# A change to a kernel

A Trainium2 kernel in raw Bass. Each change is traced through the code before it is run; then its result is given, and at the end why.

## The inputs

From the reference program:

~~~python
D_MODEL = 1024
BATCH = 1
SEQ = 128
DEPTH = 2
DEC_BATCH = 1
DEC_SEQ = 256
PAST_LEN = 128
GRID_W = 64
N_HEADS = 8
QK_NOPE = 64
QK_ROPE = 32
QK_DIM = QK_NOPE + QK_ROPE
V_DIM = 64
Q_LORA = 384
KV_LORA = 256
ROPE_THETA = 10000.0
Q_BLOCK = 128
LRU_WIDTH = 1024
LRU_BLOCKS = 8
LRU_BW = LRU_WIDTH // LRU_BLOCKS
CONV_W = 4
LRU_C = 8.0
FF_HIDDEN = -(-8 * D_MODEL // (3 * 256)) * 256
N_MOD = 6
EPS = 1e-6
OFF_KV = Q_LORA
OFF_KR = OFF_KV + KV_LORA
OFF_LX = OFF_KR + QK_ROPE
OFF_LG = OFF_LX + LRU_WIDTH
OFF_MG = OFF_LG + LRU_WIDTH
IN_COLS = OFF_MG + 2 * D_MODEL
kernel_name = "hybrid_mla_rglru_diffusion_step"
~~~

The reference program's inputs, by name, type and shape:

~~~text
x_prompt: float32 [1, 128, 1024]
x_sample: float32 [1, 256, 1024]
cache_ckv: float32 [1, 2, 128, 256]
cache_krope: float32 [1, 2, 128, 32]
state_lru_fwd: float32 [1, 2, 1024]
state_lru_bwd: float32 [1, 2, 1024]
c: float32 [1, 1024]
c_ctx: float32 [1024]
w_mod: float32 [2, 1024, 6144]
b_mod: float32 [2, 6144]
g_pre_mix: float32 [2, 1024]
g_post_mix: float32 [2, 1024]
g_pre_ffn: float32 [2, 1024]
g_post_ffn: float32 [2, 1024]
w_in: float32 [2, 1024, 4768]
g_q: float32 [2, 384]
w_q_up: float32 [2, 384, 768]
g_kv: float32 [2, 256]
w_kv_up: float32 [2, 256, 1024]
w_o_mla: float32 [2, 512, 1024]
conv_w: float32 [2, 4, 1024]
conv_b: float32 [2, 1024]
w_rg: float32 [2, 2, 8, 128, 128]
b_rg: float32 [2, 2, 1024]
w_ig: float32 [2, 2, 8, 128, 128]
b_ig: float32 [2, 2, 1024]
lru_lambda: float32 [2, 2, 1024]
w_o_lru: float32 [2, 1024, 1024]
w_out: float32 [2, 1024, 1024]
w_ffn_in: float32 [2, 1024, 5632]
w_ffn_out: float32 [2, 2816, 1024]
~~~

## The kernel

This version passes the check below. Parts that the changes do not touch are left out, as marked.

~~~python
from contextlib import ExitStack
import numpy as np
import concourse.bass as bass
from concourse import mybir
P = 128
D = 1024
DEPTH = 2
PAST = 128
HEADS = 8
NOPE, ROPE, VD = 64, 32, 64
QK = NOPE + ROPE
QL, KVL = 384, 256
LRU = 1024
FF = 2816
NMOD = 6
GRID_W = 64
EPS = 1e-6
TP, TS = 128, 256
T = TP + TS
TK = T + PAST
C = D // P
# ... lines 22 to 31 left out
FR = mybir.dt.float32r
# ... lines 33 to 36 left out
GROUPS = ((0, slice(0, TP)), (1, slice(TP, T)))
# ... lines 38 to 52 left out
EARLY = 4
# ... lines 54 to 63 left out
        self.job, self.kc, self.cols, self.split, self.parts = job, kc, cols, split, parts
def plan_loads():
    loads = []
    def mod(r, quarters):
# ... lines 68 to 70 left out
        if (job, i) in SUM_AT:
            r, k = SUM_AT[job, i]
            loads.append(Load(("sum", r), 1, 1024, False, [("rows", "w_mod", k, 1, r * 512, 1024, 0)]))
    def w(job, name, c0, cols=512, chunks=(2, 2, 2, 2), second=None, gates_after=None):
# ... lines 75 to 139 left out
class Steps:
    def __init__(self, sem, known):
        self.sem, self.known = sem, known
        self.layer, self.count, self.labels = 0, 1, {}
    def begin_layer(self, l):
        self.layer = l
    def step(self, *label, by=1, layer=None):
        self.count += by
        if label:
            self.also(*label, layer=layer)
        return self.sem, by
    def value(self, l, *label):
        return self.known[l, *label] if self.known and l >= 0 else 1
    def also(self, *label, layer=None):
        layer = self.layer if layer is None else layer
        assert (layer, *label) not in self.labels, label
        self.labels[layer, *label] = self.count
def program(nc, A, plan):
    new_plan = {}
    with ExitStack() as ctx:
# ... lines 160 to 174 left out
        hh = nc.alloc_sbuf_tensor_at("act_high", [P, C, T], FR, offset=act_at)
        hl = nc.alloc_sbuf_tensor_at("act_low", [P, C, T], FR, offset=act_at + C * T * 4)
# ... lines 177 to 181 left out
        ident = sb("ident", [P, P])
# ... lines 183 to 193 left out
        mod = sb("mod", [P, NMOD * C, 2])
        scale1 = sb("scale1", [P, C, 2])
        scale2 = sb("scale2", [P, C, 2])
# ... lines 197 to 226 left out
        def region(name, at, shape, dt=F):
# ... lines 228 to 260 left out
        ytok = ybuf[:, :, :].rearrange("p c t -> p (c t)").rearrange("p (a d) -> p a d", d=D)
        gain_mix = region("gain_mix", REGION - 2 * D * 4, [P, 2, D])
        gain_ffn = nc.alloc_sbuf_tensor_at("gain_ffn", [P, 2, D], F, offset=act_at + C * T * 4)
        ROWS = {which: [nc.alloc_sbuf_tensor_at(f"{name}_{which}", [P, 2, P], F, offset=at + 1024 * i)
# ... lines 265 to 270 left out
        EARLY_ROWS = [region(f"early_{name}", 36 * TB + 8 * D + 1024 * i, [P, 2, P])
# ... lines 272 to 283 left out
        vector_done = steps("vector_done")
# ... lines 285 to 291 left out
        PE, AC, VE, GP = tensor_done, scalar_done, vector_done, gpsimd_done
# ... lines 293 to 302 left out
        def in_layer(l):
            def at(s, *label, prev=False):
                return s.sem, s.value(l - 1 if prev else l, *label)
            return at
# ... lines 307 to 348 left out
        def turn_bank(job, c):
            return bank(f"{job}_b", (2, 3, 0, 1, 2, 3, 2, 3)[c])
# ... lines 351 to 367 left out
        def _(sp):
            sp.dma_start(cache_c[0:C, 0:P], A["c_ctx"].rearrange("(n p) -> n p", p=P)).then_inc(start_load, 16)
            sp.dma_start(cache_c[C:2 * C, 0:P], A["c"].rearrange("b (n p) -> (b n) p", p=P)).then_inc(start_load, 16)
            sp.dma_start(ident[:, :], A["ident"]).then_inc(start_load, 16)
# ... lines 372 to 381 left out
            for l in range(DEPTH):
# ... lines 383 to 385 left out
                def vector_rows(l):
                    if l > 0:
                        sp.wait_ge(*in_layer(l - 1)(PE, "par"))
                        sp.sem_inc(sync_passed, 1)
                    for dst, rows in ((rows_a, ROWS_A), (rows_b, ROWS_B)):
                        for name, (r0, k) in rows.items():
                            src = A[name]
                            if name.startswith("state"):
                                src = src[0:1, l:l + 1, :].rearrange("b a (n p) -> (b a n) p", p=P)
                            elif len(src.shape) == 3:
                                src = src[l:l + 1, :, :].rearrange("a w (n p) -> (a w n) p", p=P)
                            else:
                                src = src[l:l + 1, :].rearrange("a (n p) -> (a n) p", p=P)
                            sp.dma_start(dst[r0:r0 + k, :], src).then_inc(*rows_full.step(by=16))
                    rows_full.also("all", layer=l)
                def gain_inputs(which):
                    sp.wait_ge(*(at(PE, "scores", 23) if which == "mix" else at(PE, "fi10", 3)))
                    sp.sem_inc(sync_passed, 1)
                    r0 = GAINS[which][0]
                    bias = A["b_mod"][l:l + 1, 512 * r0:512 * r0 + D]
                    post = A["g_post_mix" if which == "mix" else "g_post_ffn"][l:l + 1, :]
# ... lines 407 to 412 left out
                def early_inputs():
                    sp.wait_ge(*at(VE, "y", "mix", 0, 1))
                    sp.sem_inc(sync_passed, 1)
                    bias = A["b_mod"][l + 1:l + 2, 512 * EARLY:512 * EARLY + D]
# ... lines 417 to 476 left out
                for n, load in enumerate(LOADS):
# ... lines 478 to 515 left out
                    layer = l + 1 if load.job[0] == "sum" and load.job[1] not in GAINS["ffn"] else l
                    for part in load.parts:
                        if part[0] == "rows":
                            _, name, k0, kc, c0, cols, o = part
                            dst = slot[:, 0:load.kc * load.cols].rearrange("p (k n) -> p k n", n=load.cols)
                            src = A[name][layer:layer + 1, k0 * P:(k0 + kc) * P, c0:c0 + cols]
                            sp.dma_start(dst[:, :, o:o + cols], src.rearrange("a (k p) n -> p (a k) n", p=P)
                                         ).then_inc(*full.step(by=16))
                        else:
                            _, name, d, n0, o = part
                            dst = slot[:, o:o + 256].rearrange("p (n e) -> p n e", e=P)
                            src = A[name][l:l + 1, d, n0:n0 + 2, :, :]
                            sp.dma_start(dst, src.rearrange("a n k e -> k (a n) e")).then_inc(*full.step(by=16))
                    full.also("load", n)
            for a in TILES:
                for h in range(2):
                    half = slice(512 * h, 512 * h + 512)
                    sp.wait_ge(*in_layer(DEPTH - 1)(VE, "x", "ffn", a, h))
                    if a == 0:
                        dst = A["y_prompt"].rearrange("b t d -> (b t) d")[:, half]
                    else:
                        dst = A["y_sample"][0:1, P * (a - 1):P * a, half].rearrange("b p d -> (b p) d")
                    sp.dma_start(dst, x[:, a, half]).then_inc(end_store, 16)
# ... lines 539 to 541 left out
        def _(gp):
# ... lines 543 to 552 left out
            for l in range(DEPTH):
                at = in_layer(l)
# ... lines 555 to 569 left out
                query_prompt(1)
                key_turned(6)
                key_turned(7)
        @block.tensor
        def _(pe):
            def first_turned(at, c, tiles, label):
                for a in tiles:
                    pe.wait_ge(*at(AC, "diag", a))
                    ins = nc.tensor.matmul(turn_bank("fo", c)[:, P * a:P * a + P], x[:, a, P * c:P * c + P], rstd[:, P * a:P * a + P],
                                           start=True, stop=True)
# ... lines 580 to 586 stand in the diff
            pe.sem_inc(PE.sem, 1)
            pe.wait_ge(start_load, 16 * 3)
            nc.tensor.transpose(ps[7][:, 0:2 * C], cache_c[0:2 * C, 0:P], ident[0:2 * C, 0:2 * C]).then_inc(start_pe, 2)
            pe.wait_ge(start_gp, 7)
            pe.wait_ge(start_ac, 1)
            for l in range(DEPTH):
                at = in_layer(l)
                for own_steps in (PE,):
                    own_steps.begin_layer(l)
                def banks_free(job):
                    for (s, *label), prev in reads_before(job):
                        pe.wait_ge(*at(s, *label, prev=prev))
                def split_job(job, high, low, ready=None, ready_high=None, groups=None, after=None, between=None, bank_free=None):
                    if bank_free is None:
                        banks_free(job)
                    loads = of_job(job)
                    k = 0
                    total = sum(LOADS[n].kc for n in loads)
                    for i, n in enumerate(loads):
                        load = LOADS[n]
                        s = SIDX[n] % SPL
                        pe.wait_ge(*at(AC, "high", n))
                        view = [w[:, 0:load.kc * load.cols].rearrange("p (k n) -> p k n", n=load.cols) for w in (wh[s], wl[s])]
                        for kk in range(load.kc):
                            gs = groups or [slice(g * P, g * P + P) for g in range(load.cols // P)]
                            if ready is not None:
                                pe.wait_ge(*at(*ready_high, k))
                            for g, cols in enumerate(gs):
                                if k == 0 and bank_free is not None:
                                    pe.wait_ge(*at(*bank_free, g))
                                nc.tensor.matmul(bank(job, g)[:, 0:T], view[0][:, kk, cols], high[:, k, :], start=k == 0, stop=False)
                            if kk == 0:
                                pe.wait_ge(*at(VE, "low", n))
                            if ready is not None:
                                pe.wait_ge(*at(*ready, k))
                            for g, cols in enumerate(gs):
                                o = bank(job, g)[:, 0:T]
                                nc.tensor.matmul(o, view[0][:, kk, cols], low[:, k, :], start=False, stop=False)
                                ins = nc.tensor.matmul(o, view[1][:, kk, cols], high[:, k, :], start=False,
                                                       stop=k == total - 1)
                                if k == total - 1:
                                    ins.then_inc(*PE.step(job, g))
                                elif kk == load.kc - 1 and g == len(gs) - 1:
                                    ins.then_inc(*PE.step())
                                if kk == load.kc - 1 and g == len(gs) - 1:
                                    PE.also("used", n)
                                if between is not None:
                                    between(len(gs) * k + g, len(gs) * total)
                            k += 1
                        if job in HOSTED and i in (0, 2):
                            mod_products(HOSTED[job], job, (0, 1) if i == 0 else (2, 3))
                        if after is not None and i in after:
                            after[i]()
                def mod_products(r, job, quarters):
                    for i in quarters:
                        n = of_job(("mod", r))[i]
                        if not runs(l, "mod", r):
                            PE.also("used", n)
# ... lines 645 to 654 left out
                def mod_fold(r):
                    if not runs(l, "mod", r):
# ... lines 657 to 684 left out
                def next_turned():
                    pe.wait_ge(*at(VE, "next_rows"))
                    nc.tensor.transpose(bank("fo_b", 3)[:, P:2 * P], next_rows[:, :], ident[:, :]).then_inc(*PE.step("next_turned"))
                def late_sums_out():
                    row_sums(bank("fo_b", 2)[:, T:512], LATE).then_inc(*PE.step("late_sums"))
                def late_rows_turned():
                    pe.wait_ge(*at(VE, "late_rows"))
                    nc.tensor.transpose(bank("fo_b", 3)[:, T:512], late_rows[:, :], ident[:, :]).then_inc(*PE.step("late_turned"))
                def gain_sums(which, job):
                    o = bank(f"{job}_b", 2)
                    if which == "mix":
                        pe.wait_ge(*at(VE, "partial", 5))
                        pe.wait_ge(*at(VE, "mix", 7))
                        for i, r in enumerate(GAINS[which]):
# ... lines 699 to 702 left out
                    else:
                        pe.wait_ge(*at(VE, "summed", 10))
                        for i, r in enumerate(GAINS[which]):
# ... lines 706 to 711 left out
                def token_job(job, high, low, ready, after, begin_b, behind_first=None):
# ... lines 713 to 715 left out
                    def products(a, h, i):
# ... lines 717 to 719 left out
                        toks = slice(P * a, P * a + P)
                        o = token_bank(job, a, h)[:, :]
                        for kk in range(2):
                            k = 2 * i + kk
                            nc.tensor.matmul(o, high[:, k, toks], view[0][:, kk, :], start=k == 0, stop=False)
                            nc.tensor.matmul(o, high[:, k, toks], view[1][:, kk, :], start=False, stop=False)
                            ins = nc.tensor.matmul(o, low[:, k, toks], view[0][:, kk, :], start=False, stop=k == 2 * pairs - 1)
                        return ins
                    for i in range(pairs - 2):
                        pe.wait_ge(*at(VE, "low", loads[2 * i]))
                        pe.wait_ge(*at(VE, ready, 2 * i + 1))
# ... lines 731 to 744 left out
                        if i in after:
                            after[i]()
                    for a in TILES:
                        for h in range(2):
                            for i in (pairs - 2, pairs - 1):
                                pe.wait_ge(*at(VE, ready, 2 * i + 1))
                                pe.wait_ge(*at(VE, "low", loads[2 * i + h]))
                                ins = products(a, h, i)
                            ins.then_inc(*PE.step(job, a, h))
                            if (a, h) == (TILES[0], 1) and behind_first is not None:
                                behind_first()
                            if a == TILES[-1]:
                                for i in (pairs - 2, pairs - 1):
                                    PE.also("used", loads[2 * i + h])
                def turn_first(lp, pre, job):
# ... lines 760 to 765 stand in the diff
                    for a in (1, 2):
# ... lines 767 to 782 stand in the diff
                        for c in places.get(i, ()):
                            turn_next(lp, pre, job, c)
                    return between
                def first_product(half, i):
                    r = FIRST[half][i]
                    pe.wait_ge(start_mod[r], 16)
                    if half == 1:
                        pe.wait_ge(*at(AC, "moved", 2 + i))
                    o = ps[(2, 4)[half] + i]
                    for k in range(C):
                        q = (k + r) % 4
# ... lines 794 to 796 left out
                def first_fold(half, i):
                    r = FIRST[half][i]
                    pe.wait_ge(start_fold, 16)
                    pe.wait_ge(*at(VE, "first", r))
                    for g in range(4):
                        ins = nc.tensor.matmul(ps[(1, 4)[half]][:, 8 * i + 2 * g:8 * i + 2 * g + 2],
# ... lines 803 to 813 left out
                if l == 0:
                    for a in range(3):
# ... lines 816 to 818 left out
                        for c in range(4):
                            first_turned(at, c, (a,), "turned" if a == 2 else f"turned{a}")
                    pe.wait_ge(*at(rows_full, "all"))
                    nc.tensor.transpose(ps[0][:, 0:NA], rows_a[0:NA, :], ident[0:NA, 0:NA])
                    nc.tensor.transpose(ps[0][:, NA:NA + NB], rows_b[0:NB, :], ident[0:NB, 0:NB]).then_inc(*PE.step("par"))
                    first_fold(0, 0)
                    def late_turned(c):
                        pe.wait_ge(*at(AC, "moved", (c - 4, c - 2)[c > 5]))
                        first_turned(at, c, range(3), "turned")
                    late_turned(4)
                    first_product(0, 1)
                    late_turned(5)
                    first_fold(0, 1)
                    late_turned(6)
# ... lines 833 to 839 stand in the diff
                    j = c % 2
                    s = SIDX[n] % SPL
                    pe.wait_ge(*at(VE, "low", n))
                    banks_free(f"gate{c}")
                    pe.wait_ge(*at(VE, "xc_low", c))
                    for q in range(4):
                        cols = slice(256 * q + P * j, 256 * q + P * j + P)
                        o = bank(f"gate{c}", q)[:, 0:T]
                        nc.tensor.matmul(o, wh[s][:, cols], xch[:, c % 2, :], start=True, stop=False)
                        nc.tensor.matmul(o, wh[s][:, cols], xcl[:, c % 2, :], start=False, stop=False)
                        nc.tensor.matmul(o, wl[s][:, cols], xch[:, c % 2, :], start=False, stop=True
                                         ).then_inc(*PE.step("gate", c, q))
                    if j == 1:
                        PE.also("used", n)
                def gates_between(b, places):
                    def between(i, count):
                        if i in places:
                            gate_block(4 * b + places.index(i))
                    return between
                def once(at_product, do):
                    def between(i, count):
                        if i == at_product:
                            do()
                    return between
# ... lines 864 to 871 left out
                def keys():
# ... lines 873 to 876 left out
                    for k in range(KC):
                        nc.tensor.transpose(bank("small", 0)[:, k * P:k * P + P], cache_c[:, k * P:k * P + P], ident[:, :])
                    nc.tensor.transpose(bank("small", 1)[:, 0:P], cache_k[:, :, :].rearrange("p q r -> p (q r)"), ident[:, :]
                                        ).then_inc(*PE.step("cache"))
                    tail = slice(P - ROPE, P)
# ... lines 882 to 884 left out
                def rows_out():
# ... lines 886 to 890 left out
                    for k in range(KC):
                        nc.tensor.transpose(bank("outs", 0)[:, k * P:k * P + P], qkv[:, QC + k, 0:TP], ident[:, :])
                    nc.tensor.transpose(bank("outs", 1)[:, 0:P], qkv[:, QC + KC, 0:TP], ident[:, :])
                    nc.tensor.transpose(bank("outs", 2)[0:2 * C, 0:P], hst[:, :, :].rearrange("p d c -> p (d c)"), ident[:, :]
                                        ).then_inc(*PE.step("outs"))
                    if l + 1 < DEPTH:
                        pe.wait_ge(*in_layer(l + 1)(rows_full, "all"))
                        nc.tensor.transpose(bank("outs", 3)[:, 0:NA], rows_a[0:NA, :], ident[0:NA, 0:NA])
                        nc.tensor.transpose(bank("outs", 3)[:, NA:NA + NB], rows_b[0:NB, :], ident[0:NB, 0:NB]
                                            ).then_inc(*PE.step("par_next"))
                split_job("qk", hh, hl, between=gates_between(0, (5, 11, 17, 23)))
                split_job("kr", hh, hl, groups=[slice(0, P), slice(160 - P, 160)])
                split_job("gg0", hh, hl)
                split_job("gg1", hh, hl, between=gates_between(1, (5, 11, 17, 23)))
                split_job("m2a", hh, hl, between=once(15, latent_norms))
                split_job("m2b", hh, hl)
                split_job("m1a", hh, hl, between=once(20, keys))
                split_job("m1b", hh, hl, between=once(20, rows_out))
# ... lines 909 to 987 left out
                def turn(s):
# ... lines 989 to 992 left out
                    for k in range(n):
                        ins = nc.tensor.transpose(bank("attn", 2)[:, k * P:k * P + P],
                                                  sq[s % 2][:, k * P:k * P + P], ident[:, :])
                    ins.then_inc(*PE.step("turn", s))
                def values(s):
# ... lines 998 to 1001 left out
                    for j, k in enumerate(tiles):
                        for e in (s, s + 1):
                            h, q = head_tile(e)
                            half = slice(64 * (h % 2), 64 * (h % 2) + 64)
                            ins = nc.tensor.matmul(bank("attn", 3)[half, q * P:q * P + P], vv[:, k, h * VD:h * VD + VD],
                                                   sq[2 + e % 2][:, j * P:j * P + P], start=j == 0, stop=j == len(tiles) - 1)
                    ins.then_inc(*PE.step("values", s + 1))
                    PE.also("values", s)
# ... lines 1010 to 1015 left out
                def merged_first():
                    loads = of_job("om0")
                    def products(g, k):
# ... lines 1019 to 1022 left out
                        cols = slice(P * g, P * g + P)
# ... lines 1024 to 1045 left out
                    PE.also("used", loads[1])
                def attention_steps(first):
                    start = 0 if first else 4
                    def between(i, count):
# ... lines 1050 to 1052 left out
                            n, count = i - start, count - start - (0 if first else 3)
                            steps = 11 if first else 12
                            if n < count and (n + 1) * steps // count > n * steps // count:
                                attention_step(first + n * steps // count)
                    return between
                split_job("ol0", hh, hl, ready=(VE, "lru_low"), ready_high=(AC, "lru_high"), between=attention_steps(0))
                attention_step(12)
                split_job("ol1", hh, hl, between=attention_steps(13), bank_free=(VE, "mix_lru"))
                merged_first()
                split_job("om1", oh, ol)
                token_job("wo", hh, hl, "mix_low", {0: lambda: gain_sums("mix", "wo")} if l == 0 else {}, lambda: pe.wait_ge(*at(VE, "mix", 5)))
# ... lines 1064 to 1070 stand in the diff
                    if l + 1 < DEPTH:
                        next_sums()
                token_job("fo", hidh, hidl, "hid_low", {2: output_sums, **({4: next_turned, 8: late_sums_out} if l + 1 < DEPTH else {})},
                          lambda: banks_free("fo_b"), late_rows_turned if l + 1 < DEPTH else None)
                if l + 1 < DEPTH:
                    turn_first(l + 1, "mix", "fo")
        @block.scalar
        def _(ac):
            ac.wait_ge(start_pe, 2)
            ac.wait_ge(start_gp, 7)
# ... lines 1081 to 1085 left out
            for l in range(DEPTH):
                at = in_layer(l)
                for own_steps in (AC,):
                    own_steps.begin_layer(l)
                def highs(job, i, ahead=0, layer=l):
                    upto = layer * len(SPLIT) + SIDX[of_job(job)[i]] + ahead
                    while made[0] <= upto:
                        lm, m = divmod(made[0], len(SPLIT))
                        n = SPLIT[m]
                        atm = in_layer(lm)
                        ac.wait_ge(*atm(raw_full[m % RAW], "load", n))
                        ac.wait_ge(*atm(PE, "used", SPLIT[m - SPL], prev=m < SPL))
                        for high, w in pieces(LOADS[n], wh[m % SPL], raw[m % RAW]):
                            nc.scalar.activation(high, w, ACT.Copy).then_inc(*AC.step())
                        AC.also("high", n, layer=lm)
                        made[0] += 1
                def square(src, col, *label, layer=l):
                    if used[0] >= 3:
                        ac.wait_ge(AC.sem, used[1][-3])
                    nc.scalar.activation(squares_out[used[0] % 3], src, ACT.Square, accum_out=ss[:, col:col + 1]
# ... lines 1106 to 1108 left out
                def sum_bias(col, bias):
                    ac.wait_ge(*last(l, AC))
                    nc.scalar.activation(ss[:, bias:bias + 1], ss[:, col:col + 1], ACT.Identity, scale=1.0 / D, bias=epsc[:, 0:1]
                                         ).then_inc(*AC.step())
                def root(col, bias, out, *label, layer=l):
                    ac.wait_ge(*last(l, AC))
                    nc.scalar.activation(ss[:, out:out + 1], ss[:, col:col + 1], ACT.Ln, scale=1.0 / D, bias=ss[:, bias:bias + 1]
                                         ).then_inc(*AC.step())
                    ac.wait_ge(*last(l, AC))
                    nc.scalar.activation(ss[:, out:out + 1], ss[:, out:out + 1], ACT.Exp, scale=-0.5).then_inc(*AC.step(*label, layer=layer))
                def y_square(job, post, a, h):
                    ac.wait_ge(*at(PE, job, a, h))
                    square(token_bank(job, a, h)[:, :], 2 * a + h, "ysq", post, a, h)
                    if h == 0:
                        sum_bias(2 * a, 12 + a)
                    else:
                        root(2 * a + 1, 12 + a, 18 + a, "y_root", post, a)
                def x_square(ready, pre, lp, a, h):
                    if ready is not None:
                        ac.wait_ge(*ready)
                    by_vector = a == 0 and ready is not None
# ... lines 1130 to 1133 left out
                    else:
                        if by_vector:
                            ac.wait_ge(*in_layer(lp)(VE, "first_half", pre))
                        root(7 + 2 * a, 15 + a, 21 + a, "x_root", pre, a, layer=lp)
                        if ready is None:
                            ac.wait_ge(*last(l, AC))
                            nc.scalar.activation(rstd[:, P * a:P * a + P], ident[:, :], ACT.Copy, scale=ss[:, 21 + a:22 + a]
                                                 ).then_inc(*AC.step("diag", a))
                def seam(job, post, pre, lp, next_job):
                    def y(a, h):
                        y_square(job, post, a, h)
                    def xs(a, h):
                        if pre is not None:
                            x_square(at(VE, "x", post, a, h), pre, lp, a, h)
                    for a, h in ((1, 0), (1, 1)):
                        y(a, h)
                    xs(1, 0)
                    xs(1, 1)
                    y(2, 0)
                    y(2, 1)
                    xs(2, 0)
                    y(0, 0)
                    xs(2, 1)
                    y(0, 1)
# ... lines 1158 to 1170 stand in the diff
                    nc.scalar.activation(dst[:, :], src[:, 0:T], ACT.Ln, scale=1.0 / n, bias=epsc[:, 0:1]
                                         ).then_inc(*AC.step("rs", which))
                    ac.wait_ge(*last(l, AC))
                    nc.scalar.activation(dst[:, :], dst[:, :], ACT.Exp, scale=-0.5).then_inc(*AC.step("rstd", which))
                def make_high(dst, src, label, *out):
                    ac.wait_ge(*label)
                    nc.scalar.activation(dst, src, ACT.Copy).then_inc(*AC.step(*out))
                if l == 0:
                    nc.scalar.preload_act_table_set(EXP_LN)
                    ac.wait_ge(start_load, 16 * 3)
                    for a in range(3):
                        ac.wait_ge(start_x[min(a, 1)], 16)
                        for h in range(2):
                            x_square(None, "mix", 0, a, h)
                    for c in range(6):
                        if c == 5:
                            highs("lx0", 0)
                        ac.wait_ge(*at(PE, "turned", "mix", c))
                        nc.scalar.activation(qkv[:, c, :], turn_bank("fo", c)[:, 0:T], ACT.Copy).then_inc(*AC.step("moved", c))
                    act_highs("mix", 0, "lx0", {1: 1, 3: 2, 5: 3})
                ac.wait_ge(*at(VE, "abslam"))
                nc.scalar.activation(lam[0][:, :], lam[1][:, :], ACT.Exp, scale=-1.0).then_inc(*AC.step("explam"))
                highs("lx1", 0)
                ac.wait_ge(*at(VE, "onelam"))
                nc.scalar.activation(lam[1][:, :], lam[2][:, :], ACT.Ln).then_inc(*AC.step("lnlam"))
                highs("lx1", 3)
                def conv_centre(b):
                    for c in range(4 * b, 4 * b + 4):
                        ac.wait_ge(*at(PE, f"lx{b}", c % 4))
                        nc.scalar.activation(xc[:, c, :], bank(f"lx{b}", c % 4)[:, 0:T], ACT.Identity,
                                             scale=par_col("conv_w", 2 * C + c), bias=par_col("conv_b", c)
                                             ).then_inc(*AC.step("conv", c))
                conv_centre(0)
                highs("qk", 0)
                make_high(xch[:, 0, :], xc[:, 0, :], at(VE, "conv", 0), "xc_high", 0)
                highs("gates0", 0)
                make_high(xch[:, 1, :], xc[:, 1, :], at(VE, "conv", 1), "xc_high", 1)
                highs("qk", 1)
                conv_centre(1)
                highs("qk", 2)
# ... lines 1211 to 1213 left out
                def lru_gates(b, after):
                    for j in range(4):
# ... lines 1216 to 1218 left out
                        for q in range(4):
                            ac.wait_ge(*at(PE, "gate", c, q))
                            dst = (r_ if q < 2 else i_)[:, q % 2, j, :]
                            nc.scalar.activation(dst, bank(f"gate{c}", q)[:, 0:T], ACT.Sigmoid,
                                                 bias=par_col("b_rg" if q < 2 else "b_ig", C * (q % 2) + c)
                                                 ).then_inc(*AC.step())
                        AC.also("gate", c)
                        ac.wait_ge(*last(l, AC))
                        for d in range(2):
                            nc.scalar.activation(tau[:, d, j, :], r_[:, d, j, :], ACT.Tanh,
                                                 scale=decay[:, C * d + c:C * d + c + 1]).then_inc(*AC.step())
                        AC.also("tau", c)
                        if c + 2 < (6, 8)[b]:
                            gate_input_high(c + 2)
                        highs(*after[j])
                def lru_coefficients(b, after):
# ... lines 1235 to 1237 left out
                    for e in range(len(order) + 2):
                        if e < len(order):
# ... lines 1240 to 1244 left out
                            nc.scalar.activation(t[e % 2][:, :], r_[:, d, j, :], ACT.Exp, scale=ndecay2[:, k:k + 1]).then_inc(*AC.step())
                            nc.scalar.activation(r_[:, d, j, :], r_[:, d, j, :], ACT.Exp, scale=ndecay[:, k:k + 1]
                                                 ).then_inc(*AC.step("a", c, d))
                        if e >= 2 and e % 2 == 0:
# ... lines 1249 to 1251 left out
                            nc.scalar.activation(tau[:, :, j, :], tau[:, :, j, :], ACT.Ln, bias=epsc[:, 1:2]).then_inc(*AC.step())
                            ac.wait_ge(*last(l, AC))
                            nc.scalar.activation(tau[:, :, j, :], tau[:, :, j, :], ACT.Exp, scale=0.5).then_inc(*AC.step("root", c))
# ... lines 1255 to 1262 left out
                def latents(c):
# ... lines 1264 to 1267 left out
                    nc.scalar.activation(qkv[:, c, :], bank(job, b)[:, 0:T], ACT.Copy).then_inc(*AC.step("qkv", c))
# ... lines 1269 to 1273 left out
                for c in range(4):
                    ac.wait_ge(*at(PE, "gg0", c))
                    nc.scalar.activation(ybuf[:, c, :], bank("gg0", c)[:, 0:T], ACT.Copy).then_inc(*AC.step("gate_input", c))
# ... lines 1277 to 1302 left out
                for k in range(KC):
                    nc.scalar.activation(ch[:, k, T:TK], bank("small", 0)[:, k * P:k * P + P], ACT.Copy).then_inc(*AC.step())
# ... lines 1305 to 1309 left out
                nc.scalar.activation(out_c[:, :], bank("outs", 0)[:, 0:KVL], ACT.Copy).then_inc(*AC.step())
                nc.scalar.activation(out_k[:, :], bank("outs", 1)[:, P - ROPE:P], ACT.Copy).then_inc(*AC.step())
                nc.scalar.activation(out_h[:, :], bank("outs", 2)[0:2 * C, 0:P], ACT.Copy).then_inc(*AC.step("outs"))
# ... lines 1313 to 1321 left out
                for j in range(2):
                    for g in range(3):
                        ac.wait_ge(*at(PE, "qn", 3 * j + g))
                        if g < 2:
                            for e in range(2):
                                nc.scalar.activation(qt(4 * j + 2 * g + e)[0:NOPE, :], bank(f"qn{j}", g)[NOPE * e:NOPE * e + NOPE, 0:T],
                                                     ACT.Copy, scale=SCALE).then_inc(*AC.step())
# ... lines 1329 to 1344 left out
                for g in range(4):
                    ac.wait_ge(*at(PE, "vv", g))
                    nc.scalar.activation(vv[:, g, :], bank("vv", g)[:, :], ACT.Copy).then_inc(*AC.step("vv", g))
                highs("ol0", 1)
                def turned(s):
# ... lines 1350 to 1357 left out
                def out_high(g):
                    ac.wait_ge(*at(PE, "values", 6 * g + 5))
                    nc.scalar.activation(oh[:, g, :], bank("attn", 3)[:, 0:T], ACT.Copy).then_inc(*AC.step("o_high", g))
# ... lines 1361 to 1410 left out
        def _(ve):
# ... lines 1412 to 1415 left out
            for l in range(DEPTH):
# ... lines 1417 to 1421 left out
                def lows(job, i, ahead=0, layer=l):
                    upto = layer * len(SPLIT) + SIDX[of_job(job)[i]] + ahead
                    while made[0] <= upto:
                        lm, m = divmod(made[0], len(SPLIT))
                        n = SPLIT[m]
                        ve.wait_ge(*in_layer(lm)(AC, "high", n))
# ... lines 1428 to 1435 left out
                def sum_chunk(r, k):
                    n = of_job(("sum", r))[k]
                    if runs(l, "sum", r):
# ... lines 1439 to 1441 left out
                        if (r, k) == (8, 0):
                            ve.wait_ge(*at(PE, "gain_sums", "ffn"))
# ... lines 1444 to 1461 left out
                def mod_partial(r):
                    if not runs(l, "mod", r):
                        VE.also("partial", r)
# ... lines 1465 to 1471 left out
                def mod_result(r):
                    if not runs(l, "mod", r):
                        VE.also("mod", r)
# ... lines 1475 to 1480 left out
                    rows = mod[:, 4 * r:4 * r + 4, :]
                    for g, o in enumerate(fold_tiles(r)):
# ... lines 1483 to 1485 left out
                    bias = par[:, 4 * r:4 * r + 4].rearrange("p (g a) -> p g a", a=1).to_broadcast([P, 4, 2])
                    nc.vector.tensor_tensor(rows, rows, bias, ALU.add).then_inc(*VE.step("mod", r))
# ... lines 1488 to 1493 left out
                def turned_mods(turned, r):
                    rows = turned.rearrange("p (b m) -> p b m", b=4)[:, :, 0:8].rearrange("p b (r g) -> p r b g", g=2)
                    bias = par[:, 4 * r:4 * r + 16].rearrange("p (r b a) -> p r b a", b=4, a=1).to_broadcast([P, 4, 4, 2])
                    nc.vector.tensor_tensor(mod[:, 4 * r:4 * r + 16, :].rearrange("p (r b) g -> p r b g", b=4), rows, bias, ALU.add
# ... lines 1498 to 1504 left out
                def gain_rows(which, job):
                    bias, post, row = ROWS[which]
# ... lines 1507 to 1509 left out
                    nc.vector.tensor_tensor(row[:, :, :], sums, bias[:, :, :], ALU.add).then_inc(*VE.step())
                    own()
                    nc.vector.tensor_tensor(row[:, :, :], row[:, :, :], post[:, :, :], ALU.mult).then_inc(*VE.step("gain_rows", which))
                def early_rows():
                    bias, post, row = EARLY_ROWS
                    ve.wait_ge(*at(gain_full, "early_inputs"))
                    for i in range(2):
                        ve.wait_ge(*at(PE, "fi5", i))
                        nc.vector.tensor_tensor(row[:, i, :], bank("fi5", i)[:, T:512], bias[:, i, :], ALU.add).then_inc(*VE.step())
                    own()
                    nc.vector.tensor_tensor(row[:, :, :], row[:, :, :], post[:, :, :], ALU.mult).then_inc(*VE.step("early_rows"))
                def vec2(name):
                    return par_cols(name).rearrange("p (g a) -> p g a", a=1).to_broadcast([P, C, 2])
                def gain(dst, m, name, label, chunks=slice(0, C)):
                    own()
                    nc.vector.scalar_tensor_tensor(out=dst[:, chunks, :], in0=mod[:, m * C + chunks.start:m * C + chunks.stop, :], scalar=1.0,
                                                   in1=vec2(name)[:, chunks, :], op0=ALU.add, op1=ALU.mult).then_inc(*VE.step(*label))
                def shifted(pre, lp, job, dst_scale, shift, c, g):
                    toks = GROUPS[g][1]
                    src = qkv[:, c, :] if (pre, lp) == ("mix", 0) and c < 6 else turn_bank(job, c)
                    nc.vector.tensor_scalar(t[c % 2][:, toks], src[:, toks], dst_scale[:, c, g:g + 1],
                                            mod[:, shift * C + c, g:g + 1], ALU.mult, ALU.add).then_inc(*VE.step())
                def normalise(pre, lp, job, next_job, dst_scale, shift, after, chunks=range(C), early=()):
                    atp = in_layer(lp)
                    def low(c):
                        ve.wait_ge(*atp(AC, "hh", pre, c))
                        nc.vector.tensor_tensor(hl[:, c, :], t[c % 2][:, :], hh[:, c, :].bitcast(F), ALU.subtract
                                                ).then_inc(*VE.step("h", pre, c, layer=lp))
                    own()
                    for c in early:
                        ve.wait_ge(*atp(PE, "turn_sample", pre, c))
                        shifted(pre, lp, job, dst_scale, shift, c, 1)
                        VE.also("sample", pre, c, layer=lp)
                    if early:
                        scaled(pre, lp, 0)
                    for c in chunks:
                        ve.wait_ge(*(atp(AC, "moved", c) if (pre, lp) == ("mix", 0) and c < 6 else atp(PE, "turned", pre, c)))
                        if c >= 2:
                            own()
                        for g in range(2):
                            if g == 0 or c not in early:
                                shifted(pre, lp, job, dst_scale, shift, c, g)
                        VE.also("hfull", pre, c, layer=lp)
                        if c > chunks[0]:
                            low(c - 1)
                        if c in after:
                            lows(next_job, after[c], layer=lp)
                    low(chunks[-1])
# ... lines 1558 to 1572 stand in the diff
                        half = slice(512 * h, 512 * h + 512)
                        ve.wait_ge(*at(AC, "y_root", post, a))
                        ve.wait_ge(*at(VE, "y", post, a, h))
                        nc.vector.scalar_tensor_tensor(out=x[:, a, half], in0=ytok[:, a, half], scalar=ss[:, 18 + a:19 + a], in1=x[:, a, half],
                                                       op0=ALU.mult, op1=ALU.add).then_inc(*VE.step("x", post, a, h))
                    own()
                    ve.wait_ge(*at(gain_full, "spread", post))
                    for a in TILES:
                        if a == 0 and pre is not None:
                            scaled(pre, lp, 1)
                        y(a, 0)
                        if a == 0 and pre is not None:
                            scaled(pre, lp, 2)
                        y(a, 1)
                        if (post, a) == ("ffn", TILES[0]) and pre is not None:
# ... lines 1588 to 1590 left out
                    if pre is not None:
                        ve.wait_ge(*in_layer(lp)(AC, "first_half", pre))
                        nc.vector.tensor_scalar(ss[:, 15:16], ss[:, 6:7], 1.0 / D, EPS, ALU.mult, ALU.add
                                                ).then_inc(*VE.step("first_half", pre, layer=lp))
                def first_mods(half):
                    def copied(i):
                        r = FIRST[half][i]
                        ve.wait_ge(*at(PE, "first", r))
                        nc.vector.tensor_copy(tok_flat[:, 512 * r:512 * r + 512], ps[(2, 4)[half] + i][:, :]).then_inc(*VE.step("first", r))
                    def added(i):
                        r = FIRST[half][i]
                        ve.wait_ge(*at(PE, "first_fold", FIRST[half][i if half == 0 else 1]))
                        bias = par[:, 4 * r:4 * r + 4].rearrange("p (g a) -> p g a", a=1).to_broadcast([P, 4, 2])
                        o = ps[(1, 4)[half]][:, 8 * i:8 * i + 8].rearrange("p (g c) -> p g c", c=2)
                        nc.vector.tensor_tensor(mod[:, 4 * r:4 * r + 4, :], o, bias, ALU.add).then_inc(*VE.step())
                    copied(0)
                    if half == 0:
# ... lines 1608 to 1612 left out
                    lows("lx0", 2 * half)
                    if half == 1:
                        added(0)
                    added(1)
                if l == 0:
                    for half in range(2):
                        chunks = slice(4 * half, 4 * half + 4)
                        first_mods(half)
                        gain(scale1, 1, "g_pre_mix", ("scale1", half), chunks)
                        normalise("mix", 0, "fo", "lx0", scale1, 0, ({2: 1}, {6: 3})[half], range(C)[chunks])
# ... lines 1623 to 1664 left out
                def scans(c, j):
# ... lines 1666 to 1675 left out
                    for g, toks in GROUPS:
                        init = 0.0 if g == 0 else par_col("state_lru_bwd", c)
                        nc.vector.tensor_tensor_scan(tau[:, 1, j, toks][:, ::-1], r_[:, 1, j, toks][:, ::-1],
                                                     i_[:, 1, j, toks][:, ::-1], init, ALU.mult, ALU.add).then_inc(*VE.step())
# ... lines 1680 to 1824 left out
                def turn_query(j):
                    ve.wait_ge(*at(PE, "qrot", j))
                    turned = sq[j]
# ... lines 1828 to 1893 left out
                for c in range(C):
# ... lines 1895 to 1900 left out
                    nc.vector.tensor_tensor(ybuf[:, c, :], ybuf[:, c, :], t[c % 2][:, :], ALU.add).then_inc(*VE.step("mix", c))
# ... lines 1902 to 1961 left out
def constants():
# ... lines 1963 to 1968 left out
    half = ROPE // 2
# ... lines 1970 to 1977 left out
def tensors(nc, arrays):
    A = {n: nc.dram_tensor(f"in_{n}", a.shape, F, kind="ExternalInput").ap() for n, a in arrays.items()}
    A.update({n: nc.dram_tensor(f"out_{n}", shape, F, kind="ExternalOutput").ap() for n, shape in _OUTS})
# ... lines 1981 to 1992 left out
~~~

## The check

Each version is built for the chip and then run in the instruction-level simulator with its race detector on. The run must end, and the outputs must be finite and agree with the reference within bounds. A version can fail by a data race, a semaphore race, a deadlock, NaN or inf, wrong values, a read of memory that it has not written, or a refusal by the build. The simulator fills memory that was never written with NaN and refuses most reads of bytes that still belong to an earlier tile.

## Change 1, to the kernel above

~~~diff
--- before.py
+++ after.py
@@ -580,7 +580,7 @@
                 ins.then_inc(*PE.step(label, "mix", c, layer=0))
             def turned(at, pre, job, c, tiles, *label, layer):
                 for a in tiles:
-                    pe.wait_ge(*at(VE, "scaled", pre, a, c // 4))
+                    pe.wait_ge(*at(VE, "scaled", pre, a, int(c >= (2 if a == 0 else 4))))
                     ins = nc.tensor.transpose(turn_bank(job, c)[:, P * a:P * a + P], ytok[:, a, P * c:P * c + P], ident[:, :])
                 ins.then_inc(*PE.step(*label, pre, c, layer=layer))
             tok_flat = ybuf[:, :, :].rearrange("p c t -> p (c t)")
@@ -760,6 +760,8 @@
                     atp = in_layer(lp)
                     for c in (0, 1):
                         turned(atp, pre, job, c, (1,), "turn_first", layer=lp)
+                    for c in (2, 3, 2, 3):
+                        nc.tensor.transpose(turn_bank(job, c)[:, P:2 * P], ytok[:, 1, P * c:P * c + P], ident[:, :])
                     for c in (0, 1):
                         turned(atp, pre, job, c, (2,), "turn_sample", layer=lp)
                     pe.wait_ge(*at(VE, "y", {"ffn": "mix", "mix": "ffn"}[pre], 0, 1))
@@ -767,16 +769,19 @@
                         for c in (2, 3):
                             turned(atp, pre, job, c, (a,), f"turn{a}", layer=lp)
                     for a in (1, 2):
-                        for c in (2, 3, 2, 3):
+                        for c in (2, 3, 2, 3, 2, 3, 2, 3):
                             nc.tensor.transpose(turn_bank(job, c)[:, P * a:P * a + P], ytok[:, a, P * c:P * c + P], ident[:, :])
                     for c in range(4):
                         if c < 2:
                             pe.wait_ge(*atp(VE, "sample", pre, c))
+                        if c == 0:
+                            pe.wait_ge(*atp(AC, "sample_high", pre))
                         turned(atp, pre, job, c, (0,), "turned", layer=lp)
-                    turn_next(lp, pre, job, 4)
                 def turn_next(lp, pre, job, c):
                     atp = in_layer(lp)
                     pe.wait_ge(*atp(VE, "hfull", pre, c - (4 if c < 6 else 2)))
+                    if c < 6:
+                        pe.wait_ge(*atp(AC, "hh", pre, c - 4))
                     turned(atp, pre, job, c, TILES, "turned", layer=lp)
                 def turn_between(lp, pre, job, places):
                     def between(i, count):
@@ -833,7 +838,7 @@
                     late_turned(7)
                     split_job("lx0", hh, hl, ready=(VE, "h", "mix"), ready_high=(AC, "hh", "mix"), between=opening_between)
                 else:
-                    split_job("lx0", hh, hl, ready=(VE, "h", "mix"), ready_high=(AC, "hh", "mix"), between=turn_between(l, "mix", "fo", {3: (5,), 11: (6,), 15: (7,)}))
+                    split_job("lx0", hh, hl, ready=(VE, "h", "mix"), ready_high=(AC, "hh", "mix"), between=turn_between(l, "mix", "fo", {1: (4,), 3: (5,), 11: (6,), 15: (7,)}))
                 split_job("lx1", hh, hl)
                 def gate_block(c):
                     n = of_job(f"gates{c // 4}")[c % 4 // 2]
@@ -1064,7 +1069,7 @@
                 turn_first(l, "ffn", "wo")
                 for j in range(FC // 2):
                     split_job(f"fi{j}", hh, hl, ready=(VE, "h", "ffn") if j == 0 else None, ready_high=(AC, "hh", "ffn"),
-                              between=turn_between(l, "ffn", "wo", {3: (5,), 11: (6,), 15: (7,)}) if j == 0 else None,
+                              between=turn_between(l, "ffn", "wo", {1: (4,), 3: (5,), 11: (6,), 15: (7,)}) if j == 0 else None,
                               after={1: early_sums_out} if j == 5 and l + 1 < DEPTH else None)
                 def output_sums():
                     gain_sums("ffn", "fo")
@@ -1158,13 +1163,30 @@
                     xs(0, 0)
                     xs(0, 1)
                     if pre is not None:
-                        highs(next_job, 1, layer=lp)
-                        act_highs(pre, lp, next_job, {1: 2, 4: 3})
-                def act_highs(pre, lp, next_job, after):
+                        dst_scale, shift, ready = {"ffn": (scale2, 3, "scale2"), "mix": (scale1, 0, "scale1")}[pre]
+                        ac.wait_ge(*at(VE, ready))
+                        for c in (0, 1):
+                            ac.wait_ge(*in_layer(lp)(PE, "turn_sample", pre, c))
+                            high_of(turn_bank(job, c), dst_scale, shift, pre, lp, c, 1)
+                        AC.also("sample_high", pre, layer=lp)
+                        def prompt_high(c):
+                            ac.wait_ge(*in_layer(lp)(PE, "turned", pre, c))
+                            high_of(turn_bank(job, c), dst_scale, shift, pre, lp, c, 0)
+                            if c == 1:
+                                highs(next_job, 1, layer=lp)
+                        act_highs(pre, lp, next_job, {1: 2, 4: 3}, {0: prompt_high, 1: prompt_high})
+                def high_of(src, dst_scale, shift, pre, lp, c, g):
+                    toks = GROUPS[g][1]
+                    nc.scalar.activation(hh[:, c, toks], src[:, toks], ACT.Identity, scale=dst_scale[:, c, g:g + 1],
+                                         bias=mod[:, shift * C + c, g:g + 1]).then_inc(*AC.step(*(("hh", pre, c) if g == 0 else ()), layer=lp))
+                def act_highs(pre, lp, next_job, after, made_of=()):
                     atp = in_layer(lp)
                     for c in range(C):
-                        ac.wait_ge(*atp(VE, "hfull", pre, c))
-                        nc.scalar.activation(hh[:, c, :], t[c % 2][:, :], ACT.Copy).then_inc(*AC.step("hh", pre, c, layer=lp))
+                        if c in made_of:
+                            made_of[c](c)
+                        else:
+                            ac.wait_ge(*atp(VE, "hfull", pre, c))
+                            nc.scalar.activation(hh[:, c, :], t[c % 2][:, :], ACT.Copy).then_inc(*AC.step("hh", pre, c, layer=lp))
                         if c in after:
                             highs(next_job, after[c], layer=lp)
                 def inverse_root(which, src, n, dst=rstd):
@@ -1558,15 +1580,14 @@
                 def scaled(pre, lp, a):
                     ve.wait_ge(*in_layer(lp)(AC, "x_root", pre, a))
                     own()
-                    for h in range(2):
-                        half = slice(512 * h, 512 * h + 512)
+                    for h, half in enumerate((slice(0, 256), slice(256, D)) if a == 0 else (slice(0, 512), slice(512, D))):
                         nc.vector.tensor_scalar(ytok[:, a, half], x[:, a, half], ss[:, 21 + a:22 + a], None, ALU.mult
                                                 ).then_inc(*VE.step("scaled", pre, a, h, layer=lp))
                 def residual(job, post, pre, lp):
                     gains = GAIN[post]
                     def y(a, h):
                         half = slice(512 * h, 512 * h + 512)
-                        ve.wait_ge(*at(AC, "ysq", post, a, h))
+                        ve.wait_ge(*at(PE, job, a, h))
                         nc.vector.tensor_tensor(ytok[:, a, half], token_bank(job, a, h)[:, :], gains[:, min(a, 1), half], ALU.mult
                                                 ).then_inc(*VE.step("y", post, a, h))
                     def add(a, h):
~~~

### Trace

1. The diff, in order.
- `turned`: the half index of the "scaled" wait becomes `int(c >= (2 if a == 0 else 4))`.
- `turn_first`: four unlabelled transposes for c = 2, 3, 2, 3 go in before the `y` wait; the later fillers double; a `sample_high` wait is added at c == 0; `turn_next(4)` leaves.
- `turn_next`: an extra AC "hh" wait for c < 6.
- The `lx0` and `fi0` places gain `1: (4,)`.
- `seam` and `act_highs`: ScalarE makes hh chunks 0 and 1 straight from `turn_bank`.
- `scaled`: tile 0 is split at 256.
- `residual.y`: waits on PE instead of on AC "ysq".

2. Scaled split. Could chunk c read columns of `ytok` not yet written? For a == 0, half 0 covers 0:256, which is chunks 0 and 1, and half 1 covers 256:1024, chunks 2 to 7. `int(c >= 2)` gives 0 for c = 0 and 1, and 1 for c = 2. For the other tiles the split is at 512, and c = 3 gives 0 while c = 4 gives 1. This agrees with the writer, so it closes.

3. Moved `turn_next(4)`. Chunk 4 uses `(2, 3, 0, 1, 2, 3, 2, 3)[4]` = b-bank 2, which chunk 0 also uses. Its readers are now VectorE `shifted` for chunk 0 ("hfull" 0) and ScalarE `high_of` for chunk 0 ("hh" 0), and both waits stand before the transpose. It is issued at product 1 of `lx0` or `fi0`, where k = 0, and needs only chunk 0 from both engines. That is no circle: the AC "hh" 0 step follows "turned" 0, which PE has already issued. Chunk 5 has the same form with chunk 1. Chunks 6 and 7 return to b-banks 2 and 3 and wait for "hfull" 4 and 5, unaltered; their hh is made from `t`. Closes.

4. New ScalarE reads. `high_of` for the sample group waits for "turn_sample" of its own c, and scale readiness by `ac.wait_ge(*at(VE, ready))`. The prompt transposes of c = 0 go into the same bank, so could PE write while ScalarE reads? `pe.wait_ge(*atp(AC, "sample_high", pre))` stands in front, and the VE "sample" waits cover the other reader. Writing hh early: the last PE readers (`wo` products for "ffn", `fi` products for "mix") precede "turn_sample" in PE's order, and matmuls complete in program order by the Trainium skill's TensorE page. The label "hh" is stepped at g == 0 only, which follows the sample half. `low(c)` waits for that. Closes for hh.

5. The two-reader question. VectorE `shifted` for early c and ScalarE `high_of` both wait only for "turn_sample" c, and both read the same bank at columns 128:384. Likewise `y(a, h)` now waits for `at(PE, job, a, h)`, and ScalarE `square` for the same token bank waits for the same PE label. Removing the "ysq" wait leaves these two engines unordered on one bank. The Trainium skill's PSUM page says ScalarE-read with VectorE-read on one bank and quadrant raises a collision as well. This is a possible bank conflict; whether the simulator reports read against read is not shown in the printed lines.

6. The inserted transposes. The lines are:
`turned(atp, pre, job, c, (1,), "turn_first", layer=lp)` for c = 0, 1, then
`for c in (2, 3, 2, 3): nc.tensor.transpose(turn_bank(job, c)[:, P:2 * P], ytok[:, 1, P * c:P * c + P], ...)`, then `turn_sample`, then `pe.wait_ge(*at(VE, "y", ..., 0, 1))`.
`turn_bank` for c = 2 and 3 is b-bank 0 and 1. The target columns are 128:256 on all partitions, 512 bytes of each bank's row.
Their source is also looser: chunks 2 and 3 of tile 1 lie in half 0, covered by the earlier wait for "scaled" tile 1 half 0. The source closes.

7. Question: are b-banks 0 and 1 free at that time? The passing order put every write to chunks 2 and 3 after the wait for `y(0, 1)`, the last token read. The body of `token_bank` is left out. Six token outputs of 512 fp32 fill six banks; b-banks 2 and 3 carry the gain sums, late sums and late rows during `fo`, leaving b-banks 0 and 1 for two of the six. The wait names tile 0, half 1, and the `turned` calls just behind it, for tile 1's chunks 2 and 3, need no tile-0 data from `ytok`. So that wait serves the bank contents: tile 0's two halves.

8. Running the engines at this seam. PE finishes tiles in `TILES` order, with tile 0 last, as `seam` (1, 2, 0) and the `a == 0` branches suggest. VectorE runs y(1), y(2), `scaled(pre, lp, 1)`, y(0, 0), `scaled(pre, lp, 2)`, y(0, 1). PE's c = 0 and c = 1 waits are met after the first half of `scaled(…, 1)`, which lies before y(0, 0) on VectorE's queue. PE then writes b-bank 0 and 1 at columns 128:256 with no further wait. y(0, 0) and y(0, 1) still have to read all 512 columns of those banks, and ScalarE's squares of (0, 0) and (0, 1) wait on PE only for its token labels.

9. Could anything hold PE back? The four transposes have no wait of their own. The c = 1 "turn_first" wait asks for the same label as c = 0. The Trainium skill says engines synchronise only through semaphores, so a write by PE and reads by VectorE and ScalarE of the same bytes are unordered. `y(0, 1)` comes even later, behind `scaled(…, 2)`, which waits for "x_root" 2. Transposes overwrite, so 128 columns of each half of tile 0's product would be replaced as well, giving wrong values if the run went on.

10. The doubled fillers later in `turn_first` stand behind the `y` wait and rewrite the same bytes with the same source; the reads of chunks 2 and 3 wait for "turned". Closes.

11. Weighing. The early fillers into b-banks 0 and 1 precede the wait that releases those banks, at the first seam (`wo` to `ffn`) on every schedule the semaphores allow. The two-reader conflicts of step 5 point to the same class. Wrong values would follow, but a race detector meets the unordered PE write first. The forecast is a data race in PSUM; the remaining doubt is the omitted `token_bank`.

Verdict before the run: it fails with a data race (chance of passing: 5 in 100).

### Result

The version failed with a data race.

~~~text
PsumBankConflict: PSUM bank conflict (core 0): DVE READ(bank4) and the earlier Activation READ(bank4) both use PSUM bank 4, partitions 0-31, and nothing orders them: the earlier instruction is Activation instruction #367 and engine DVE is only synchronized with Activation instructions through #366.
Prior Instruction I-10515 : ACT Activation wait:S[scalar_done]>=10 out=[dt.float32@sq_set:[[1536, 128], [1, 512]], dt.float32@sums_set+2:[[24, 128], [1, 1]]] in=[dt.float32@bank4_set:[[512, 128], [1, 512]], 0, 1, 0] func=ActivationFunctionType.Square  update:S[scalar_done]++1
Current Instruction I-13139 : DVE TensorTensor wait:S[tensor_done]>=267 out=[dt.float32@ybuf_set+1024:[[3072, 128], [1, 512]]] in=[dt.float32@bank4_set:[[512, 128], [1, 512]], dt.float32@gain_mix_77_set+1024:[[2048, 128], [1, 512]]] op=AluOpType.mult  update:S[vector_done]++1
~~~

## Trying a fix

Step 5 found this: DVE I-13139 waits only for `tensor_done`>=267, so its read of bank4 is unordered behind Activation #367, the Square. Restore "ysq"; order both `high_of`/`shifted` read pairs too. Step 7's early fillers must target banks already free.

~~~diff
--- before.py
+++ after.py
@@ -761,5 +761,5 @@
                     for c in (0, 1):
                         turned(atp, pre, job, c, (1,), "turn_first", layer=lp)
-                    for c in (2, 3, 2, 3):
+                    for c in (0, 1, 0, 1):
                         nc.tensor.transpose(turn_bank(job, c)[:, P:2 * P], ytok[:, 1, P * c:P * c + P], ident[:, :])
                     for c in (0, 1):
@@ -1168,4 +1168,5 @@
                         for c in (0, 1):
                             ac.wait_ge(*in_layer(lp)(PE, "turn_sample", pre, c))
+                            ac.wait_ge(*in_layer(lp)(VE, "sample", pre, c))
                             high_of(turn_bank(job, c), dst_scale, shift, pre, lp, c, 1)
                         AC.also("sample_high", pre, layer=lp)
@@ -1569,4 +1570,6 @@
                         if c >= 2:
                             own()
+                        if c in early:
+                            ve.wait_ge(*atp(AC, "hh", pre, c))
                         for g in range(2):
                             if g == 0 or c not in early:
@@ -1588,5 +1591,5 @@
                     def y(a, h):
                         half = slice(512 * h, 512 * h + 512)
-                        ve.wait_ge(*at(PE, job, a, h))
+                        ve.wait_ge(*at(AC, "ysq", post, a, h))
                         nc.vector.tensor_tensor(ytok[:, a, half], token_bank(job, a, h)[:, :], gains[:, min(a, 1), half], ALU.mult
                                                 ).then_inc(*VE.step("y", post, a, h))
~~~

The token banks are read by ScalarE, then VectorE; sample columns by VectorE, then ScalarE; prompt columns by ScalarE, then VectorE. The fillers rewrite tile 1 in the banks that "turn_first" already took, before any reader's "turn_sample". "hh" 0 and 1 need only "turned" and the sample steps, all earlier on VectorE, so no circle shows. The main risk is a left-out `lows` call that now waits for `highs` moved behind chunk 1. Chance of passing: 72 in 100.

The patched version failed with a data race.

~~~text
RaceCondition: Single-core race (core 0)
READ(t0) without proper synchronization with prior op WRITE(t0) which is DVE instruction #517, but this READ is only synchronized with DVE instructions through #515.
Prior Instruction I-13195 : DVE TensorScalarPtr wait:S[scalar_done]>=398 out=[dt.float32@t0_set:[[384, 128], [1, 128]]] in=[dt.float32@bank2_set:[[512, 128], [1, 128]], dt.float32@scale2_set:[[16, 128], [1, 1]], dt.float32@mod_set+48:[[96, 128], [1, 1]]] op0=AluOpType.mult reverse0=False op1=AluOpType.add reverse1=False apply_transpose=False is_tensor_scalar_addr=False is_scalar_tensor_tensor=False is_tensor_tensor_scan=False negate_second_output=False  update:S[vector_done]++1
[cut]
~~~

### A second try, on top of the first

The bank conflict is gone, and a race that it hid now shows; the message is cut after the prior instruction. DVE #517, I-13195, writes the prompt columns of t0 from bank2: `shifted` for chunk 0. The unordered reader is likely `low(0)`, which waits only for "hh" 0. Before change 1, ScalarE made that chunk from `t` behind "hfull" 0, so "hh" 0 carried the write's completion. `prompt_high` now waits for PE "turned" 0, hence for "scaled" 0 half 0, the #515 of the message; half 1 is then #516 and the `t` write #517. The new `high_of` path set it off. `low` has to wait for its own chunk's "hfull"; placed there, the wait covers chunk 1 as well.

~~~diff
--- before.py
+++ after.py
@@ -1556,4 +1556,5 @@
                     atp = in_layer(lp)
                     def low(c):
+                        ve.wait_ge(*atp(VE, "hfull", pre, c))
                         ve.wait_ge(*atp(AC, "hh", pre, c))
                         nc.vector.tensor_tensor(hl[:, c, :], t[c % 2][:, :], hh[:, c, :].bitcast(F), ALU.subtract
~~~

"hfull" of chunk c is labelled at the count of its last `shifted`, ahead of `low(c)` on VectorE's own queue, so the wait orders the `t` read and cannot close a circle. For later chunks "hh" already implied it. What remains is any other order that "hh" 0 and 1 used to carry in left-out code, and a `lows` call whose `highs` now comes later; neither shows in the printed lines. Chance of passing: 77 in 100.

The patched version passed the check.

The pass bears out the lost order on `t`; the reader, cut from the message, stays inferred as `low(0)`. The added waits cure both faults, though no run tested the `sample` and "hh" waits or the filler banks alone, and the patched version was not run on a chip. It takes back one part of the change, the wait of `y(a, h)` on PE's label, and puts the other paired reads in order; fillers still run early, in other banks. The "hfull" wait could stand under `c in early` only.

## Why change 1 failed

The rule comes from the first message and the PSUM page named in step 5: two engines may not access one bank and quadrant at once, reads included. Before the change, `at(AC, "ysq", post, a, h)` protected the token banks by putting VectorE's read behind ScalarE's.

The second race has its own rule: VectorE's queue order alone does not order its later read of `t` behind the write, so the check asks for a wait that covers the write. ScalarE's copy out of `t` behind "hfull" had supplied that wait through "hh"; `high_of` reads the bank instead and does not.

A chip would be harmed when the two bank reads overlap, which one release makes likely: the page measures ScalarE-read with VectorE-read as `PSUM_COLLISION`, mostly with wrong data.

The trace in hindsight. The outcome was reached by a wrong leading cause: step 11 chose PE's fillers of steps 6 to 9. Step 5 had the true pair, but called it only "possible" and left open whether read against read is reported; the message settles that it is.

False: step 11, "a race detector meets the unordered PE write first"; the report is DVE READ against Activation READ on bank 4, at `y(1, 0)`.

Steps 7 to 9 and "on every schedule" in step 11 rest on the left-out `token_bank`, so the filler overwrite of b-banks 0 and 1 is likely, not run. The patched version does not have it: its early fillers use c = 0 and 1, in b-banks 2 and 3.

Step 5 also missed the prompt halves, where `shifted` and `high_of` both waited for "turned". Step 4 followed "hh" into `low(c)` and closed "for hh", but did not ask what still ordered the read of `t` there; the second message reports that lost order.

To carry over. When a wait on another reader of a PSUM bank is replaced by a wait on the writer, check whether the two readers, on ScalarE and VectorE, are still ordered: read against read on one bank and quadrant counts as a conflict. When a step's producer changes its source, check which other orders its label used to carry.
